# A change to a kernel

A Trainium2 kernel in Tile. Each change is traced through the code before it is run; then its result is given, and at the end why.

## The inputs

From the reference program:

~~~python
D_MODEL = 1024
BATCH = 1
SEQ = 256
DEPTH = 2
DEC_BATCH = 1
DEC_SEQ = 1024
PAST_LEN = 256
GRID_W = 64
EPS = 1e-6
H_A = 8
Q_LORA = 256
KV_LORA = 128
NOPE = 64
ROPE = 32
V_A = 64
D_A = H_A * V_A
ROPE_FREQ = ROPE // 4
ROPE_THETA = 10000.0
Q_BLOCK = 128
H_B = 4
DK_B = 128
DV_B = 128
D_B = H_B * DV_B
CONV_K = 3
CHUNK = 64
D_MIX = D_A + D_B
IN_SIZES = (Q_LORA, KV_LORA, ROPE, D_A, H_B * DK_B, H_B * DK_B, H_B * DV_B, D_B, 2 * H_B, 2 * H_B)
IN_DIM = Q_LORA + KV_LORA + ROPE + D_A + 2 * H_B * DK_B + H_B * DV_B + D_B + 4 * H_B
kernel_name = "hybrid_mla_gdn_diffusion_step"
F32 = jnp.float32
_drawn_inputs = setup_inputs
def setup_inputs(seed: int = 0) -> dict:
    key = jax.random.key(seed)
    ks = jax.random.split(key, 24)
    nrm = lambda k, shape, s: jax.random.normal(k, shape, F32) * s
    dt = jnp.exp(jax.random.uniform(ks[20], (DEPTH, 2, H_B), F32, np.log(1e-3), np.log(1e-1)))
    return {
        "x_prompt": nrm(ks[0], (BATCH, SEQ, D_MODEL), 1.0),
        "x_sample": nrm(ks[1], (DEC_BATCH, DEC_SEQ, D_MODEL), 1.0),
        "cache_ckv": nrm(ks[2], (DEC_BATCH, DEPTH, PAST_LEN, KV_LORA), 1.0),
        "cache_kpe": nrm(ks[3], (DEC_BATCH, DEPTH, PAST_LEN, ROPE), 1.0),
        "state_gdn": nrm(ks[4], (DEC_BATCH, DEPTH, 2, H_B, DK_B, DV_B), 0.1),
        "c": nrm(ks[5], (DEC_BATCH, D_MODEL), 1.0),
        "c_ctx": nrm(ks[6], (D_MODEL,), 1.0),
        "norm_w": 1.0 + nrm(ks[7], (DEPTH, D_MODEL), 0.02),
        "w_ada": nrm(ks[8], (DEPTH, D_MODEL, 3 * D_MODEL), D_MODEL ** -0.5),
        "b_ada": nrm(ks[9], (DEPTH, 3 * D_MODEL), 0.02),
        "w_in": nrm(ks[10], (DEPTH, D_MODEL, IN_DIM), D_MODEL ** -0.5),
        "q_a_norm": 1.0 + nrm(ks[11], (DEPTH, Q_LORA), 0.02),
        "w_qb": nrm(ks[12], (DEPTH, Q_LORA, H_A * (NOPE + ROPE)), Q_LORA ** -0.5),
        "kv_a_norm": 1.0 + nrm(ks[13], (DEPTH, KV_LORA), 0.02),
        "w_kvb": nrm(ks[14], (DEPTH, KV_LORA, H_A * (NOPE + V_A)), KV_LORA ** -0.5),
        "conv_w": nrm(ks[15], (DEPTH, CONV_K, 3 * H_B * DK_B), CONV_K ** -0.5),
        "a_log": jnp.log(jax.random.uniform(ks[16], (DEPTH, 2, H_B), F32, 1.0, 16.0)),
        "dt_bias": dt + jnp.log(-jnp.expm1(-dt)),
        "o_norm": 1.0 + nrm(ks[17], (DEPTH, DV_B), 0.02),
        "w_out": nrm(ks[18], (DEPTH, D_MIX, D_MODEL), D_MIX ** -0.5),
        "final_norm": 1.0 + nrm(ks[19], (D_MODEL,), 0.02),
    }
def setup_inputs(seed=0):
    import zlib
    import numpy as np
    out = dict(_drawn_inputs(seed))
    spreads = {}
    factors = {'cache_ckv': 4.987,
     'cache_kpe': 8.0,
     'q_a_norm': 8.0,
     'o_norm': 6.249,
     'final_norm': 2.829}
    for name, (base, spread) in spreads.items():
        noise = np.random.default_rng([zlib.crc32(name.encode()), seed]).standard_normal(out[name].shape)
        drawn = base * np.exp(spread * noise) if base else spread * noise
        out[name] = __import__('jax').numpy.asarray(drawn.astype(out[name].dtype))
    for name, factor in factors.items():
        out[name] = (out[name] * factor).astype(out[name].dtype)
    return out
~~~

## The kernel

This version passes the check below. Parts that the changes do not touch are left out, as marked.

~~~python
from collections import deque
from contextlib import ExitStack, contextmanager
import numpy as np
import concourse.bass as bass
from concourse import mybir
F32 = mybir.dt.float32
F32R = mybir.dt.float32r
AF = mybir.ActivationFunctionType
ALU = mybir.AluOpType
AX = mybir.AxisListType
PSUM = bass.MemoryType.PSUM
DRAM = bass.MemoryType.DRAM
P = 128
DM = 1024
KD = DM // P
SEQ = 256
NS = 1024
T = SEQ + NS
NT = T // P
PAST = 256
NK = T + PAST
DEPTH = 2
HA = 8
# ... lines 24 to 26 left out
SCALE = 96.0 ** -0.5
BLK = ((0, 256), (256, 512), (768, 512))
TP = T + 2
NEG = -1e30
XB = 6
# ... lines 32 to 43 stand in the diff
    def __init__(self, prio, gen, t):
        self.prio, self.gen, self.t = prio, gen, t
        self.q, self.wait = deque(), None
class Sched:
    CODE = {"PE": 0, "S": 1, "V": 2, "G": 3, "D": 4}
    LAT = (
        {"PE": 0, "S": 197, "V": 196, "G": 200, "D": 200},
        {"PE": 230, "S": 142, "V": 141, "G": 190, "D": 124},
# ... lines 52 to 64 left out
    half = None
# ... lines 66 to 68 left out
        self.flags = set()
        self.t = 0.0
    def add(self, prio, gen):
        Sched.push(lambda: self.th.append(Thread(prio, gen, self.t)))
    def flag(self, name):
        Sched.push(lambda: self.flags.add(name))
# ... lines 75 to 80 left out
    def run(self):
        while self.th:
            best = None
            for t in self.th:
# ... lines 85 to 92 left out
                elif t.wait is None or t.wait in self.flags:
                    r = t.t
                elif t.wait == "bank" and Sched.banks:
                    r = max(t.t, min(Sched.banks))
                else:
                    continue
                if best is None or (r, t.prio) < best[:2]:
                    best = (r, t.prio, t)
            assert best, [(t.gen, t.wait) for t in self.th]
            r, _, t = best
            if t.q:
# ... lines 104 to 110 stand in the diff
            Sched.active = t
            try:
                w = next(t.gen)
# ... lines 114 to 121 left out
    def side(self, prio):
        th, old = Thread(prio, iter(()), self.t), Sched.active
        self.th.append(th)
        Sched.active = th
        yield
        Sched.active = old
    @staticmethod
    def force(op):
        while op in op.thread.q:
# ... lines 131 to 156 left out
    def after(x, eng, slack=0):
# ... lines 158 to 161 left out
    def span(x):
# ... lines 163 to 172 left out
        lo = int(x.offset) % row
        hi = min(lo + sum(a * (b - 1) for a, b in (ap if dram else ap[1:])), row - 1)
        if x.space == PSUM:
            lo, hi = 0, row - 1
# ... lines 177 to 179 left out
class Op:
    def __init__(self, call, eng, ns, outs, ins):
        self.call, self.eng, self.ns = call, eng, ns
        self.outs, self.ins = [Sched.span(x) for x in outs], [Sched.span(x) for x in ins]
        self.thread = Sched.active
        self.half = outs[0].start_partition() if eng == "PE" and int(outs[0].shape[0]) <= 64 else None
# ... lines 186 to 191 left out
    def blocker(self):
        for n, _ in self.outs:
            for y in Sched.pending[n]:
                if y.seq < self.seq and y.thread is not self.thread:
                    return y
        for n, _ in self.ins:
            for y in Sched.pending[n]:
                if y.seq < self.seq and y.thread is not self.thread and n in y.names:
                    return y
    def start(self, slack=0):
        s, g = Sched.clk.get(self.eng, 0.0), self.eng
        for n, sp in self.ins:
# ... lines 204 to 209 left out
        for n, sp in self.outs:
# ... lines 211 to 216 left out
            if isinstance(p, str):
                s = max(s, Sched.after(max(Sched.wr[p]), g, slack), Sched.after(max(Sched.rd[p]), g, slack))
            elif p is not None:
                s = max(s, p)
        return s
    def emit(self):
        s = self.start()
        if self.eng == "PE":
# ... lines 225 to 234 stand in the diff
            Sched.busy.append((s, e))
        if self.eng == "D":
            e = Sched.bw = max(s + 1100, Sched.bw) + self.ns
        Sched.clk[self.eng] = s + self.issue if self.eng == "D" else e
        e = int(e) * 8 + Sched.CODE[self.eng]
        for n, sp in self.ins:
            r = Sched.rd[n]
            for a, b in sp:
                r[a:b] = [max(q, e) for q in r[a:b]]
        for n, sp in self.outs:
# ... lines 245 to 251 left out
class Eng:
    def __init__(self, eng, key):
        self.eng, self.key = eng, key
    def __getattr__(self, name):
        f = getattr(self.eng, name)
        def g(*a, **k):
            aps = [x for x in list(a[1:]) + list(k.values()) if hasattr(x, "start_partition")]
            acc = k.get("accum_out")
# ... lines 260 to 281 left out
    def ns(self, name, a, k, aps):
# ... lines 283 to 312 left out
        self.pool, self.bufs, self.t0 = pool, bufs, Sched.clk.get("PE", 0.0)
    def tile(self, shape, dtype, tag=None, name=None, bufs=None):
        k = dict(name=name)
        p = self.t0
        if tag is not None:
            k["tag"] = tag
            h = Sched.hist.setdefault((id(self), tag), [])
            b = bufs or self.bufs
            if len(h) >= b:
                p = h[-b]
                while Sched.pending.get(p):
                    Sched.force(Sched.pending[p][0])
        if bufs is not None:
            k["bufs"] = bufs
        t = self.pool.tile(shape, dtype, **k)
        Sched.span(t)
        Sched.pred[t.name] = p
        if tag is not None:
            h.append(t.name)
        return t
def body(tc, I, O):
# ... lines 334 to 338 left out
    Sched.banks, Sched.active, Sched.bw = [0.0] * 7, None, 0.0
    Sched.busy.clear()
    def open_pool(stack, name, bufs=1, **k):
        return Pool(stack.enter_context(tc.tile_pool(name=name, bufs=bufs, **k)), bufs)
    PE, V, S, G, SY = Eng(nc.tensor, "PE"), Eng(nc.vector, "V"), Eng(nc.scalar, "S"), Eng(nc.gpsimd, "G"), Eng(nc.sync, "D")
    GD = Eng(nc.gpsimd, "D")
    cp = open_pool(ctx, "cp")
    dp = open_pool(ctx, "dp", space=DRAM)
    pp = open_pool(ctx, "pp", bufs=7, space=PSUM)
    sp = open_pool(ctx, "sp", space=PSUM)
    def bank(name):
        yield "bank"
        Sched.banks.remove(min(Sched.banks))
        t = pp.pool.tile([P, 512], F32, tag="mm", name=name)
        Sched.span(t)
        return t
    def free(t):
        Sched.push(lambda: Sched.banks.append(Sched.after(max(Sched.wr[t.name] + Sched.rd[t.name]), "PE")))
# ... lines 357 to 364 left out
    Sched.spin = lambda: nc.tensor.matmul(spare, ident, ident, start=True, stop=True)
    twos = cp.tile([P, 64], F32, name="twos")
# ... lines 367 to 383 left out
    def late_const():
        for t, nm in ((cwl, "convw"), (tri, "tri"), (maskd, "maskd")):
            SY.dma_start(t, I[nm])
        SY.dma_start(adt.rearrange("p a b c -> p (a b c)"), I["adt"].to_broadcast([P, DEPTH * 16]))
    def late_math():
        V.tensor_scalar(cwh.rearrange("p a b c -> p (a b c)"), cwl.rearrange("p a b c -> p (a b c)"), 0.5, None, op0=ALU.mult)
        S.activation(neg_ea, adt[:, :, 0, :], AF.Exp)
        V.tensor_scalar(neg_ea, neg_ea, -1.0, None, op0=ALU.mult)
        V.tensor_scalar(onw, vecs[:, :, 11:12], 0.5, None, op0=ALU.mult)
    xs = dp.tile([T, DM], F32, name="xs")
    gates_d = dp.tile([8, P, T], F32, name="gates_d")
# ... lines 395 to 401 stand in the diff
    def rsqrt_act(out, in_, scale=1.0, bias=0.0):
        S.activation(out, in_, AF.Ln, scale=scale, bias=bias)
        S.activation(out, out, AF.Exp, scale=-0.5)
    def ada(l, s, half, load, msb):
        c0 = s * DM + half * 512
        pt = None
        for k in range(KD):
            w = yield from load(l, k, c0)
# ... lines 410 to 418 left out
        pt = yield from bank("modtp")
# ... lines 420 to 446 left out
    def emit_h(l, t, x, hh, hl, pool, s2):
# ... lines 448 to 452 left out
        V.tensor_scalar(xn, x, rs, None, op0=ALU.mult)
        yield 0
        for k0 in (0, 4):
            pt = yield from bank("htp")
            pv = pt.rearrange("p (a b) -> p a b", a=4)
# ... lines 458 to 472 left out
    hp = open_pool(ctx, "hp", side="right")
# ... lines 474 to 478 left out
    def mixer(l, hhl):
        sd = Sched()
# ... lines 481 to 489 left out
        thg = lambda: wp.tile([P, 512], F32, tag="thg", name="thg", bufs=2)
# ... lines 491 to 541 left out
            def loads():
                for t in range(2):
                    yield from load_x(t)
                yield from load_w(0, 0)
                yield from load_w(0, 1)
                for t in range(2, XB):
                    yield from load_x(t)
                late_const()
                for t in range(XB, NT):
                    yield from load_x(t)
                yield from load_w(1, 0)
                yield from load_w(1, 1)
            def ada_init():
                n = 0
                def get(l, k, c0):
                    nonlocal n
                    if k:
                        sd.flag(f"wu{n-1}")
                    yield f"lw{n}"
                    n += 1
                    return wq[n - 1]
# ... lines 563 to 611 left out
        def load_thread(names):
# ... lines 613 to 615 left out
            for i0 in range(0, len(tl), 2):
                raws = []
                for qi, half in tl[i0 : i0 + 2]:
                    M = 80 if names[qi] == "misc" else P
# ... lines 620 to 622 left out
                for i, raw in enumerate(raws, i0):
                    qi, half = tl[i]
                    M = 80 if names[qi] == "misc" else P
# ... lines 626 to 679 left out
            rc = wp.tile([P, 2, 4], F32, tag="rc", name="rc", bufs=2)
# ... lines 681 to 736 left out
        def ada_thread():
# ... lines 738 to 742 left out
            def loads():
                for ll, s, half in jobs:
                    for k in range(KD):
                        i = len(wq)
                        if i >= 2:
                            yield f"au{i-2}"
                        w = wp.tile([P, 512], F32, tag="wa", name="wa", bufs=2)
                        c0 = s * DM + half * 512
                        SY.dma_start(w, I["w_ada"][ll, k * P : (k + 1) * P, c0 : c0 + 512])
                        wq.append(w)
                        sd.flag(f"al{i}")
                        yield 0
            def get(l, k, c0):
                nonlocal n
                if n:
                    sd.flag(f"au{n-1}")
                yield f"al{n}"
                n += 1
                return wq[n - 1]
# ... lines 762 to 765 left out
        def w_thread():
            order = ORDER.split()
            need = {'q0': 'misc2', 'lk': 'latq', 'k2': 'latk'}
# ... lines 769 to 771 left out
            acc = {}
# ... lines 773 to 776 left out
            for qi, (cur, bl) in enumerate(steps):
                if l and not qi:
                    continue
                if l == 0 and qi == 0:
                    todo = [(0, (0,)), (1, (0,)), (0, (1,))]
                elif l == 0 and qi == 1:
                    todo = [(1, (1,))]
                else:
                    todo = [(qi, (0, 1))]
                for qj, halves in todo:
                    cur, bl = steps[qj]
                    if cur in need:
                        yield need[cur]
                    M = 80 if cur == "misc" else P
                    for b in bl:
                        c0, n = BLK[b]
                        for half in halves:
# ... lines 794 to 799 left out
                            hi, lo = wtiles[qj, half]
# ... lines 801 to 804 left out
                            if b == bl[-1]:
                                sd.flag(f"rel{qj}.{half}")
                        if half:
                            evq.append((cur, b, c0, n, ps))
                            sd.flag(f"ev{len(evq)-1}")
                if qi == len(steps) - TAIL - 1:
                    sd.add(PR['oa'], open_attn())
            yield 0
# ... lines 813 to 818 stand in the diff
        def s_thread():
            yield "gdn"
            yield "misc"
# ... lines 822 to 825 left out
            SY.dma_start(tab, I["tab"])
# ... lines 827 to 883 left out
            pv = pl[:, 0:80].rearrange("p (a b) -> p a b", a=2)
# ... lines 885 to 907 left out
        hd = {}
# ... lines 909 to 947 left out
            bp = ap.tile([P, 2, NT], F32, tag="bp", name="bp", bufs=2)
# ... lines 949 to 1068 left out
            q2 = ap.tile([P, NT], F32, tag="q2", name="q2", bufs=4)
# ... lines 1070 to 1082 left out
        def g_thread(h):
# ... lines 1084 to 1127 left out
            for n in range(8):
# ... lines 1129 to 1176 left out
                for ci, d, c, samp, last in act:
                    bk = yield from bank("po")
                    po = b4(bk)
# ... lines 1180 to 1184 left out
                for ci, d, c, samp, last in act:
                    po, bk = pos[ci]
# ... lines 1187 to 1205 left out
            for c0 in range(0, T, 256):
                pt = yield from bank("otp")
                gt = ap.tile([P, 256], F32, tag="kpt", name="gt", bufs=2)
                SY.dma_start(gt, gates_d[4 + h, :, c0 : c0 + 256])
                for i in range(2):
                    PE.transpose(pt[:, i * P : (i + 1) * P], oT[:, c0 // P + i, :], ident)
                V.scalar_tensor_tensor(gt, in0=pt[:, :256], scalar=onw[:, l], in1=gt, op0=ALU.mult, op1=ALU.mult)
# ... lines 1213 to 1224 stand in the diff
                PE.transpose(pt[0:32, c * P : (c + 1) * P], ck[:, c, :], ident)
            S.copy(hi[64:96, T:NK], pt[0:32, :PAST])
            V.tensor_tensor(lo[64:96, T:NK], pt[0:32, :PAST], hi[64:96, T:NK].bitcast(F32), op=ALU.subtract)
            free(pt)
            S.copy(hi[64:96, 0:T], x.bitcast(F32))
# ... lines 1230 to 1256 stand in the diff
            pt = yield from bank("cct")
            for c in range(2):
# ... lines 1259 to 1264 stand in the diff
            nonlocal bp
            ws.close()
# ... lines 1267 to 1285 stand in the diff
            for c in "kqv":
                yield f"{c}{HB-1}"
            cs_, sn = [wp.tile([P, T], F32, tag="z", name="rt", bufs=2)[:, 0:NS] for _ in range(2)]
            SY.dma_start(cs_, I["tabq"][0])
            SY.dma_start(sn, I["tabq"][1])
            for g in range(2):
                w = wp.tile([P, 514], F32, tag="thc", name="wpe", bufs=1)[:, 0:512].rearrange("p (a b) -> p a b", a=2)
                SY.dma_start(w, I["w_qpe"][l, g])
                yield 0
                for b, (c0, n) in enumerate(BLK):
                    pts = []
                    for i in range(1 if b == 0 else 2):
                        pt = yield from bank("rp")
                        for k in range(2):
                            PE.matmul(pt[:, :n], w[:, k, i * P : (i + 1) * P], qn[:, k, c0 : c0 + n], start=(k == 0), stop=(k == 1))
                        pts.append(pt)
                        yield 0
                    A = wp.tile([P, 514], F32, tag="yc", name="ra", bufs=2)[:, :n]
                    if b == 0:
                        S.copy(A, pts[0][:, :n])
                    else:
                        B = wp.tile([P, 514], F32, tag="yc", name="rb_", bufs=2)[:, :n]
                        V.tensor_tensor(A, pts[0][:, :n], cs_[:, c0 - SEQ : c0 - SEQ + n], op=ALU.mult)
                        V.tensor_tensor(B, pts[1][:, :n], sn[:, c0 - SEQ : c0 - SEQ + n], op=ALU.mult)
# ... lines 1310 to 1322 stand in the diff
                for c in range(4):
                    PE.matmul(pt[:, c * P : (c + 1) * P], ckv[:, (c0 + c) * P : (c0 + c + 1) * P], wv[:, p * P : (p + 1) * P])
                yield 0
                S.copy(vv[:, c0 : c0 + 4, :], pt.rearrange("p (a b) -> p a b", a=4))
# ... lines 1327 to 1377 stand in the diff
                    yield f"pm{i-PMB}"
                pt = yield from bank("pm")
                for r in range(reps):
                    PE.matmul(pt[:, r * 256 : r * 256 + xn], hi[0:96, (t + r) * P : (t + r + 1) * P], kh[0:96, x0 : x0 + xn])
                with sd.side(PR["red" if h else "red0"]):
                    if reps == 1:
                        V.tensor_reduce(out, pt[:, 0:xn], axis=AX.X, op=ALU.max)
                    else:
                        V.tensor_reduce(out, pt.rearrange("p (a b) -> p a b", a=2), axis=AX.X, op=ALU.max)
                    free(pt)
# ... lines 1388 to 1408 stand in the diff
            PE.transpose(pt[0:NT, 0:P], mx, ident)
            yield 0
            mt = at["mt"]
            S.mul(mt, pt[0:NT, 0:P], -1.0)
            free(pt)
            md = dp.tile([1, T], F32, name=f"mx_d{l}_{h}")
# ... lines 1415 to 1494 stand in the diff
            sd.flag(f"ga{h}.{c0}")
            nfin.append(c0)
            if nfin.count(c0) == HA:
# ... lines 1498 to 1503 stand in the diff
            cx = open_pool(xs_, f"cx{l}", bufs=1)
            yield 0
            for e in range(8):
                hi = cw.tile([P, DM], F32R, tag=f"woh{e}", name=f"woh{e}")
                lo = cw.tile([P, DM], F32R, tag=f"wol{e}", name=f"wol{e}")
                wo.append((hi, lo))
                for hf in range(2):
                    raw = cx.tile([P, 512], F32, tag="wor", name="wor", bufs=8)
                    sl = slice(hf * 512, hf * 512 + 512)
# ... lines 1513 to 1529 left out
        def split_wo(w, e):
            hi, lo, raw = w
            S.copy(hi, raw)
            (V if len(wor) % 2 < VWO else G).tensor_tensor(lo, raw, hi.bitcast(F32), op=ALU.subtract)
        def open_c():
# ... lines 1535 to 1538 left out
            if l == DEPTH - 1:
                cc_["fn"] = hp.tile([P, DM], F32, tag="hh0", name="fn")
                SY.dma_start(cc_["fn"], I["final_norm"].to_broadcast([P, DM]))
            load_gate(2, pc)
            sd.flag("C")
            if l < DEPTH - 1:
                sd.add(6, next_w())
        def load_c():
            for t in range(NT):
                if t == 1:
                    yield f"main{HA-2}"
                    yield f"vv{HA//2-1}"
                    yield f"prep{HA-1}"
                    m1 = hp.tile([P, 4, DM], F32, tag="hh1", name="m1")
                    n1 = hp.tile([P, 2, 8, P], F32R, tag="hl1", name="n1")
                    x, of, cc_["tm"] = m1[:, 0], m1[:, 1].rearrange("p (a b) -> p a b", a=8), m1[:, 2]
                elif t == 2:
                    yield "tm0"
                    yield "C"
                if t >= 3:
                    yield f"fin{t-3}"
                if t != 1:
                    x = cc_[0 if t % 3 == 0 else 1].tile([P, DM], F32, tag="x", name="x", bufs=1 if t % 3 == 0 else 2)
                SY.dma_start(x, (I["x"] if l == 0 else xs)[t * P : (t + 1) * P, :])
# ... lines 1563 to 1566 left out
                    of = pool.tile([P, 8, P], F32, tag="of", name="of")
# ... lines 1568 to 1583 left out
        def fin(t):
# ... lines 1585 to 1596 left out
            else:
# ... lines 1598 to 1601 left out
                for hf in range(2):
                    sl = slice(hf * 512, hf * 512 + 512)
# ... lines 1604 to 1606 left out
        def mm_thread():
            for t in range(NT):
# ... lines 1609 to 1615 left out
                for hf in range(2):
                    pt = yield from bank("wop")
                    cs = slice(hf * 512, hf * 512 + 512)
# ... lines 1619 to 1627 left out
                        tm = cc_[0].tile([P, 512], F32, tag="of", name="tm0")
# ... lines 1629 to 1638 left out
        def next_w():
            yield "ld8"
            raw = cc_[0].tile([P, KD, 80], F32, tag="of", name="nraw")
            SY.dma_start(raw, I["w_misc"][l + 1])
            yield "mm8"
            hi, lo = [cc_[0].tile([P, KD, 80], F32R, tag=f"o{i}", name=f"nw{i}") for i in "hl"]
# ... lines 1645 to 1655 left out
        cs, ps_ = ExitStack(), ExitStack()
# ... lines 1657 to 1688 left out
def layout(inp):
    A = {k: np.asarray(v) for k, v in inp.items()}
    f = np.float32
    R = {}
# ... lines 1693 to 1695 left out
    tiles = [w[:, :, i * P : (i + 1) * P] for i in range(3)]
# ... lines 1697 to 1700 left out
    for nm in ("ga", "gb"):
        for i in range(4):
            tiles.append(w[:, :, off[nm] + i * P : off[nm] + (i + 1) * P])
    R["w_main"] = np.stack([t.reshape(DEPTH, KD, P, P).transpose(0, 2, 1, 3) for t in tiles], axis=1)
    kp = w[:, :, 384:416]
    misc = np.concatenate([kp, kp[:, :, sw], w[:, :, 2976:2992]], axis=2)
    R["w_misc"] = misc.reshape(DEPTH, KD, P, 80).transpose(0, 2, 1, 3)
    wq = A["w_qb"].reshape(DEPTH, 2, P, HA, 96)
    pe = wq[..., 64:].reshape(DEPTH, 2, P, 2, 4, 32)
# ... lines 1710 to 1716 stand in the diff
    R["convw"] = cw.transpose(4, 0, 3, 2, 1).reshape(P, DEPTH, 12, 3)
    col = lambda v, n: v.reshape(DEPTH, n, P).transpose(2, 0, 1)
    R["vecs"] = np.concatenate([col(A["norm_w"], 8), col(A["q_a_norm"], 2), col(A["kv_a_norm"], 1), col(A["o_norm"], 1)], axis=2)
    R["bada"] = A["b_ada"].reshape(DEPTH, 3, KD, P).transpose(3, 0, 1, 2)
    R["cvec"] = np.stack([A["c_ctx"].reshape(KD, P).T, A["c"][0].reshape(KD, P).T], axis=1)
    R["adt"] = np.stack([A["a_log"].reshape(DEPTH, 8), A["dt_bias"].reshape(DEPTH, 8)], axis=1).reshape(1, -1)
    R["final_norm"] = A["final_norm"].reshape(1, DM)
    for k in ("cache_ckv", "cache_kpe", "state_gdn", "w_ada", "w_out"):
        R[k] = A[k]
# ... lines 1726 to 1751 left out
~~~

## The check

Each version is built for the chip and then run in the instruction-level simulator with its race detector on. The run must end, and the outputs must be finite and agree with the reference within bounds. A version can fail by a data race, a semaphore race, a deadlock, NaN or inf, wrong values, a read of memory that it has not written, or a refusal by the build. The simulator fills memory that was never written with NaN and refuses most reads of bytes that still belong to an earlier tile. Tile gives a tile its slot at its first write; tiles of one tag take their slots in the order in which the code first writes them, while other ready work may be reordered; a deadlock over slots is found when the kernel is built. The race detector takes semaphore waits and drains, with what follows from them, as order. Queue order serves between TensorE's matmuls and transposes, except in the row-tile case below; on another engine it does not order a compute instruction's write after an earlier compute instruction's read, whatever the distance. It also counts as data races, when nothing orders them, two engines on one PSUM bank and 32-partition quadrant, reads included; two matmuls from different row tiles of one tiling mode into one bank and quadrant; and two Pool instructions in which different Q7 cores both read or both write the same 16 partitions, the cores being counted from each operand's start partition. A wait on an engine's compute instruction covers its earlier compute instructions. Most reads of SBUF or PSUM bytes last written under another tensor's name are refused, padding included.

## Change 1, to the kernel above

~~~diff
--- before.py
+++ after.py
@@ -32,12 +32,12 @@
 WB = 8
 TAIL = 6
 ORDER = 'misc k0 q0 k1 q1 v0 l0 l1 gb0 lk ga0 k2 q2 v1 k3 q3 v2 v3 gb1 gb2 gb3 ga1 ga2 ga3'
-PR = dict(ada=2.2, w=2.5, e=2.4, load=2.3, s=1, g=2, p=2.1, kp=2.2, q2=2.2, lat=1, oa=2.45, rope=2.44, prep0=3, prep=3, vv=3, main=4, fin=2, ex=4, red=3, red0=3, prec=5, ldc=4.5, mm=5, fc=1)
-VADD = (3, 7, 11)
+PR = dict(ada=2.2, w=2.5, e=2.4, load=2.3, s=1, g=2, p=2.1, kp=2.2, q2=2.2, lat=1, oa=2.45, rope=2.44, proj=2.445, prep0=3, prep=3, vv=3, main=4, fin=2, ex=4, la=2, red=3, red0=3, prec=5, ldc=4.5, mm=5, fc=1)
+VADD = (6,)
 VLAST = 1
 VWO = 0
 PMB = 2
-PACE = (0, 0, 0, 1, 2, 3, 4, 4, 5, 6, 7)
+PVB = 2
 def coff(c):
     return c * P + (2 if c >= 2 else 0)
 class Thread:
@@ -104,7 +104,7 @@
                 if isinstance(t.q[0], Op):
                     self.t = t.t = max(t.t, t.q[0].start())
                 Sched.step(t)
-                while t.q and isinstance(t.q[0], Op) and t.q[0].half and not t.q[0].blocker():
+                while t.q and isinstance(t.q[0], Op) and t.q[0].half is not None and not t.q[0].blocker():
                     Sched.step(t)
                 continue
             t.t, t.wait = r, None
@@ -225,10 +225,13 @@
             n = self.outs[0][0]
             if (self.half is None) != (Sched.half is None):
                 s = max(s, Sched.clk.get("PE", 0.0) + (92 if Sched.half is None else 200))
-            if self.half is not None:
-                if Sched.half not in (None, (n, self.half)) and Sched.half[0] == n:
-                    self.ns = 8
-            Sched.half = None if self.half is None else (n, self.half)
+            if self.half is None:
+                Sched.half = None
+            elif Sched.half and Sched.half[0] == n and self.half not in Sched.half[1]:
+                self.ns = 8
+                Sched.half[1].add(self.half)
+            else:
+                Sched.half = (n, {self.half})
         e = s + self.ns
         if self.eng == "PE":
             Sched.keep_warm(s)
@@ -395,7 +398,9 @@
     qn_d = dp.tile([P, 2, T], F32, name="qn_d")
     ckv_d = dp.tile([P, T], F32, name="ckv_d")
     kpe_d = dp.tile([32, T], F32, name="kpe_d")
-    qpe_d = dp.tile([2, P, T], F32, name="qpe_d")
+    qpe_d = dp.tile([2, P, 2, T], F32, name="qpe_d")
+    kx_d = dp.tile([HA // 2, P, 2, NK], F32, name="kx_d")
+    qx_d = dp.tile([HA // 2, P, 2, T], F32, name="qx_d")
     o_d = dp.tile([8, P, T], F32, name="o_d")
     gate_d = dp.tile([DEPTH, 2, DM], F32, name="gate_d")
     wz_d = [dp.tile([2, NT, P * P + P], F32, name=f"wz_d{i}") for i in range(2)]
@@ -813,6 +818,7 @@
             sd.flag("W")
             yield "evac"
             yield "rope1"
+            yield "proj"
             if l == 0:
                 yield "ada"
             open_rest()
@@ -1213,12 +1219,12 @@
                 free(pt)
                 SY.dma_start(o_d[4 + h, :, c0 : c0 + 256], gt)
             sd.flag(f"done{h}")
-        Kt, Q, vvt, at = [], [], {}, {}
+        Kt, Qh, Ql, vvt, at = [], [], [], {}, {}
         def pe_rows(s):
             hi, lo = Kt[s]
             x = lo[64:96, 0:T]
             SY.dma_start(x.bitcast(F32), kpe_d)
-            ck = bp.tile([P, 2, 32], F32, tag="pe", name="ck", bufs=3) if s else at["ck"]
+            ck = bp.tile([P, 2, 32], F32, tag="pe", name="ck", bufs=4) if s else at["ck"]
             SY.dma_start(ck, I["cache_kpe"][0, l].rearrange("(c p) f -> p c f", p=P))
             pt = yield from bank("ckt")
             for c in range(2):
@@ -1230,27 +1236,57 @@
             G.tensor_tensor(x, x.bitcast(F32), hi[64:96, 0:T].bitcast(F32), op=ALU.subtract)
             G.memset(hi[96:97, :].bitcast(F32), 1.0)
             G.memset(lo[96:97, :].bitcast(F32), 0.0)
-            G.memset(Q[s][1][96:97, :].bitcast(F32), 0.0)
-            yield 0
+            G.memset(Ql[s][96:97, :].bitcast(F32), 0.0)
+            yield 0
+        def split(x, n):
+            i = at["evn"] = at.get("evn", -1) + 1
+            ev = at["ev"][i % 2]
+            S.copy(ev[:, 0, :n], x)
+            (V if x.space == PSUM else G).tensor_tensor(ev[:, 1, :n], x, ev[:, 0, :n].bitcast(F32), op=ALU.subtract)
+            return ev[:, :, :n].bitcast(F32)
+        def proj():
+            ckv, qn = at["ckv"], at["qn"]
+            for p in range(HA // 2):
+                hw = at["hw"][p % 2]
+                for k0 in range(0, NK, 512):
+                    pt = yield from bank("kp")
+                    PE.matmul(pt, hw[:, 2, :], ckv[:, k0 : k0 + 512])
+                    yield 0
+                    SY.dma_start(kx_d[p, :, :, k0 : k0 + 512], split(pt, 512))
+                    free(pt)
+                for c0, n in BLK:
+                    pt = yield from bank("qp")
+                    for k in range(2):
+                        PE.matmul(pt[:, :n], hw[:, k, :], qn[:, k, c0 : c0 + n], start=(k == 0), stop=(k == 1))
+                    yield 0
+                    SY.dma_start(qx_d[p, :, :, c0 : c0 + n], split(pt[:, :n], n))
+                    free(pt)
+                if p + 2 < HA // 2:
+                    SY.dma_start(hw, I["w_hd"][l, p + 2])
+                yield 0
+                sd.flag(f"proj{p}")
+            sd.flag("proj")
         def open_attn():
             t1 = hp.tile([P, 4096], F32, tag="hh1", name="at1")
             t2 = hp.tile([P, 4096], F32R, tag="hl1", name="at2")
             t3 = hp.tile([P, 2048], F32R, tag="hh0", name="at3")
             t4 = hp.tile([P, 2048], F32, tag="hl0", name="at4")
             ckv, qn = t1[:, 0:NK], t1[:, NK:].rearrange("p (a b) -> p a b", a=2)
-            o = T + 256
-            small = t4[:, T:o]
-            at.update(ckv=ckv, qn=qn, qr=t4[:, 0:T], hw=[t4[:, o + 192 * i : o + 192 * i + 192].rearrange("p (a b) -> p a b", a=3) for i in range(2)])
+            small, hw = t4[:, 0:256], t4[:, 1280:2048]
+            at.update(ckv=ckv, qn=qn, hw=[hw[:, 384 * i : 384 * i + 384].rearrange("p (a b) -> p a b", a=3) for i in range(2)])
+            at["ev"] = [t4[:, 256:1280].bitcast(F32R).rearrange("p (a b) -> p a b", a=2), ap.tile([P, 2, 512], F32R, tag="ev", name="ev", bufs=1)]
             at["mx"] = [small[:, 10 * i : 10 * i + 10] for i in range(2)]
             at["mp"] = [small[:, 32 + 24 * i : 56 + 24 * i].rearrange("p (a b) -> p a b", a=8) for i in range(2)]
             at["mt"] = small[0:NT, 128:256]
             Kt.append((t2[:, 0:NK], t3[:, 0:NK]))
-            Q.append((t2[:, NK : NK + T], t2[:, NK + T : NK + 2 * T]))
+            Qh.append(t2[:, NK : NK + T])
+            Ql.append(t2[:, NK + T : NK + 2 * T])
+            for i in range(2):
+                SY.dma_start(at["hw"][i], I["w_hd"][l, i])
             SY.dma_start(ckv[:, 0:T], ckv_d)
             SY.dma_start(qn, qn_d)
-            o += 192
-            cc = t4[:, o : o + 256].rearrange("p (a b) -> p a b", a=2)
-            at["ck"] = t4[:, o + 256 : o + 320].rearrange("p (a b) -> p a b", a=2)
+            cc = thg()
+            cc, at["ck"] = [cc[:, a:b].rearrange("p (a b) -> p a b", a=2) for a, b in ((0, 256), (256, 320))]
             SY.dma_start(cc, I["cache_ckv"][0, l].rearrange("(c p) f -> p c f", p=P))
             sd.add(PR["rope"], rope())
             yield 0
@@ -1259,6 +1295,8 @@
                 PE.transpose(pt[:, c * P : (c + 1) * P], cc[:, c, :], ident)
             V.tensor_copy(ckv[:, T:NK], pt[:, :PAST])
             free(pt)
+            sd.add(PR['proj'], proj())
+            sd.add(PR['prep0'], loads(0))
             yield from pe_rows(0)
             sd.add(PR['prep0'], prep(0))
         def open_rest():
@@ -1267,19 +1305,22 @@
             bp = open_pool(bs, f"b{l}", bufs=1, side="right")
             t5 = hp.tile([P, 4096], F32R, tag="hh2", name="at5")
             t6 = hp.tile([P, 4096], F32R, tag="hl2", name="at6")
-            f6 = t6[:, NK:].bitcast(F32)
+            f6, qn = t6[:, NK:].bitcast(F32), at["qn"].rearrange("p a b -> p (a b)")
             at["ga"] = [f6[:, 0:640], f6[:, 640:1280]]
-            at["ob"] = [bp.tile([P, 512], F32, tag=f"ob{i}", name=f"ob{i}") for i in range(2)]
+            at["ob"], at["rc"] = [[qn[:, x + 512 * i : x + 512 * i + 512] for i in range(2)] for x in (0, 1024)]
+            at["pe0"] = qn[:, 2048:2304].rearrange("p (a b) -> p a b", a=2)
             wv = at["wv"] = bp.tile([P, 512], F32, tag="wv", name="wv")
             SY.dma_start(wv, I["w_v"][l])
             Kt.append((t5[:, 0:NK], t6[:, 0:NK]))
-            Q.append((t5[:, NK : NK + T], t5[:, NK + T : NK + 2 * T]))
+            Qh.extend([t5[:, NK : NK + T], t6[:, NK + T : NK + 2 * T]])
+            Ql.append(t5[:, NK + T : NK + 2 * T])
             for h in range(HA):
                 if h:
+                    sd.add(PR['prep'], loads(h))
                     sd.add(PR['prep'], prep(h))
                 if h % 2 == 0:
                     sd.add(PR['vv'], vproj(h // 2))
-                sd.add(PR['main'], main(h))
+            sd.add(PR['main'], main())
             sd.add(PR['prec'], pre_c())
         def rope():
             qn = at["qn"]
@@ -1310,13 +1351,13 @@
                         G.tensor_tensor(A, A, B, op=ALU.add)
                     for pt in pts:
                         free(pt)
-                    SY.dma_start(qpe_d[g, :, c0 : c0 + n], A)
+                    SY.dma_start(qpe_d[g, :, :, c0 : c0 + n], split(A, n))
                     yield 0
                 sd.flag(f"rope{g}")
         def vproj(p):
             ckv, wv = at["ckv"], at["wv"]
             if p:
-                yield f"prep{2*p}"
+                yield f"main{2*p-2}"
             vv = vvt[p] = bp.tile([P, NK // P, P], F32, tag="vv", name="vv", bufs=2)
             for c0 in (0, 4, 8):
                 pt = yield from bank("vp")
@@ -1327,51 +1368,34 @@
                 free(pt)
             yield 0
             sd.flag(f"vv{p}")
+        def loads(h):
+            s, p, g = h % 2, h // 2, h // 4
+            rows, pe = slice(64 * s, 64 * s + 64), slice(32 * (h % 4), 32 * (h % 4) + 32)
+            kh, kl, qh, ql = *Kt[s], Qh[h % 3], Ql[s]
+            if h >= 3:
+                yield f"main{h-3}"
+            yield f"rope{g}"
+            SY.dma_start(qh[64:96].bitcast(F32), qpe_d[g, pe, 0])
+            yield f"proj{p}"
+            SY.dma_start(qh[0:64].bitcast(F32), qx_d[p, rows, 0])
+            for i, (a, b, after) in enumerate(((0, 256, "m{}.0"), (256, 768, "m{}.4"), (768, 1280, "m{}.8"), (1280, NK, "main{}"))):
+                if h >= 2:
+                    yield after.format(h - 2)
+                SY.dma_start(kh[0:64, a:b].bitcast(F32), kx_d[p, rows, 0, a:b])
+                sd.flag(f"kk{h}.{i}")
+            SY.dma_start(ql[64:96].bitcast(F32), qpe_d[g, pe, 1])
+            SY.dma_start(ql[0:64].bitcast(F32), qx_d[p, rows, 1])
+            SY.dma_start(kl[0:64].bitcast(F32), kx_d[p, rows, 1])
+            yield 0
+            sd.flag(f"hd{h}")
         def prep(h):
             s = h % 2
-            ckv, qn = at["ckv"], at["qn"]
             if h:
                 yield f"prep{h-1}"
-            if h >= 2:
-                yield f"main{h-2}"
             if h == 1:
                 yield from pe_rows(1)
-            hw = at["hw"][s]
-            SY.dma_start(hw, I["w_hd"][l, h])
-            yield f"rope{h//4}"
-            SY.dma_start(at["qr"][64:96, :], qpe_d[h // 4, 32 * (h % 4) : 32 * (h % 4) + 32, :])
-            kh, kl = Kt[s]
-            for k0 in (0, 768):
-                pt = yield from bank("kp")
-                for j in range(2):
-                    PE.matmul(pt[64 * j : 64 * j + 64, :384], hw[:, 2, :], ckv[:, k0 + 384 * j : k0 + 384 * j + 384])
-                yield 0
-                for j in range(2):
-                    S.copy(kh[0:64, k0 + 384 * j : k0 + 384 * j + 384], pt[64 * j : 64 * j + 64, :384])
-                for j in range(2):
-                    sl = slice(k0 + 384 * j, k0 + 384 * j + 384)
-                    V.tensor_tensor(kl[0:64, sl], pt[64 * j : 64 * j + 64, :384], kh[0:64, sl].bitcast(F32), op=ALU.subtract)
-                free(pt)
-                yield 0
-            hi, lo = Q[s]
+            kh, hi = Kt[s][0], Qh[h % 3]
             mx, mp = at["mx"][s], at["mp"][s]
-            def qproj(bl):
-                pt = yield from bank("qp")
-                for j, b in enumerate(bl):
-                    c0, n = BLK[b]
-                    for k in range(2):
-                        PE.matmul(pt[64 * j : 64 * j + 64, :n], hw[:, k, :], qn[:, k, c0 : c0 + n], start=(k == 0), stop=(k == 1))
-                yield 0
-                for j, b in enumerate(bl):
-                    c0, n = BLK[b]
-                    S.copy(at["qr"][0:64, c0 : c0 + n], pt[64 * j : 64 * j + 64, :n])
-                free(pt)
-                for b in bl:
-                    c0, n = BLK[b]
-                    q = at["qr"][0:96, c0 : c0 + n]
-                    S.copy(hi[0:96, c0 : c0 + n], q)
-                    G.tensor_tensor(lo[0:96, c0 : c0 + n], q, hi[0:96, c0 : c0 + n].bitcast(F32), op=ALU.subtract)
-                yield 0
             def mxp(t, x0, xn, out, reps=1):
                 i = at["pm"] = at.get("pm", -1) + 1
                 if i >= PMB:
@@ -1388,21 +1412,18 @@
                     sd.flag(f"pm{i}")
                 yield 0
             def pace(i):
-                if h:
-                    yield f"m{h-1}.{PACE[i]}"
+                yield f"kk{h}.{i}"
+                if h >= 2:
+                    yield ("m{0}.1", "m{0}.6", "m{1}.0", "m{1}.2")[i].format(h - 2, h - 1)
             yield from pace(0)
-            yield from qproj((0,))
             yield from mxp(0, 0, 256, mx[:, 0:2], 2)
-            for b in (1, 2):
-                if b == 1:
-                    yield from pace(1)
-                    yield from qproj((1, 2))
-                for t in range(4 * b - 2, 4 * b + 2, 2):
-                    for q in (t, t + 1):
-                        yield from pace(5 * b - 3 + q - (4 * b - 2))
-                        for i, x0 in enumerate((256, 768)):
-                            yield from mxp(q, x0, 512, mp[:, q - 2, i : i + 1])
-                    yield from mxp(t, 1280, 256, mp[:, t - 2 : t, 2], 2)
+            for i, x0 in enumerate((256, 768)):
+                yield from pace(i + 1)
+                for q in range(2, NT):
+                    yield from mxp(q, x0, 512, mp[:, q - 2, i : i + 1])
+            yield from pace(3)
+            for t in range(2, NT, 2):
+                yield from mxp(t, 1280, 256, mp[:, t - 2 : t, 2], 2)
             V.tensor_reduce(mx[:, 2:NT], mp, axis=AX.X, op=ALU.max)
             yield 0
             pt = yield from bank("mxt")
@@ -1415,80 +1436,106 @@
             SY.dma_start(md.rearrange("o (t f) -> (o t) f", f=P), mt)
             SY.dma_start(hi[96:97, :].bitcast(F32), md)
             yield 0
+            yield f"hd{h}"
             sd.flag(f"prep{h}")
-        def main(h):
-            s, p, e = h % 2, h // 2, h % 2
-            if h:
-                yield f"main{h-1}"
-            if h >= 2:
-                yield f"ga{h-2}.0"
-                yield f"ga{h-2}.{SEQ}"
-            yield f"prep{h}"
-            yield f"vv{p}"
-            (kh, kl), (qh, ql) = Kt[s], Q[s]
-            vv = vvt[p]
-            ga = at["ga"][s]
-            rows = slice(64 * e, 64 * e + 64)
-            for x in range(2):
-                SY.dma_start(ga[64 * x : 64 * x + 64, 0:P], gates_d[p, rows, x * P : (x + 1) * P])
-                SY.dma_start(ga[64 * x : 64 * x + 64, P:640], gates_d[p, rows, SEQ + x * 512 : SEQ + (x + 1) * 512])
-            for kts, c0, n, g0 in ((range(0, 2), 0, P, 0), (range(2, NK // P), SEQ, 512, P)):
-                po = yield from bank("po")
-                def pv(kt, pe):
-                    for x in range(2):
-                        PE.matmul(po[64 * x : 64 * x + 64, :n], vv[:, kt, rows], pe[:, x, :n], start=(kt == kts[0]), stop=(kt == kts[-1]))
-                prev = acc = None
-                for kt in kts:
-                    if kts[0]:
-                        sd.flag(f"m{h}.{kt-2}")
-                    if acc is None:
-                        pe = acc = bp.tile([P, 2, 512], F32, tag="pe0", name="pe0", bufs=2)
-                    else:
-                        pe = bp.tile([P, 2, 512], F32, tag="pe", name="pe", bufs=3)
-                    for x in range(2):
-                        if n < 512 and x:
-                            continue
-                        w = 2 * n if n < 512 else n
-                        sp = yield from bank("sp")
-                        cs = slice(c0 + x * n, c0 + x * n + w)
-                        for i, (a, q) in enumerate(((kh, qh), (kh, ql), (kl, qh))):
-                            PE.matmul(sp[:, :w], a[0:97, kt * P : (kt + 1) * P], q[0:97, cs], start=(i == 0), stop=(i == 2))
-                        with sd.side(PR["ex"]):
-                            if n < 512:
-                                S.activation(pe[:, :, :n], sp[:, :w].rearrange("p (a b) -> p a b", a=2), AF.Exp, scale=SCALE)
-                            else:
-                                S.activation(pe[:, x, :], sp, AF.Exp, scale=SCALE)
-                            free(sp)
-                        yield 0
-                    if prev:
-                        pv(*prev)
-                        if prev[0] > kts[0]:
+        def main():
+            todo, done = [], []
+            def pv(n):
+                sums = [b for b in done if b["age"]]
+                for b in list(done):
+                    b["age"] += 1
+                    if b in sums:
+                        done.remove(b)
+                for x in todo[:n]:
+                    b, kt = x["b"], x["kt"]
+                    yield f"vv{b['h']//2}"
+                    if kt == b["kts"][0]:
+                        b["po"] = yield from bank("po")
+                for b in sums:
+                    b["pd"] = yield from bank("pd")
+                for x in todo[:n]:
+                    b, kt, m = x["b"], x["kt"], x["b"]["n"]
+                    for y in range(2):
+                        PE.matmul(b["po"][64 * y : 64 * y + 64, :m], vvt[b["h"] // 2][:, kt, b["rows"]], x["pe"][:, y, :m], start=(kt == b["kts"][0]), stop=(kt == b["kts"][-1]))
+                for b in sums:
+                    for y in range(2):
+                        PE.matmul(b["pd"][64 * y : 64 * y + 64, : b["n"]], twos, b["acc"][:, y, :])
+                yield 0
+                for b in sums:
+                    sd.add(PR["fin"], finish(b))
+                for x in todo[:n]:
+                    b, kt, m = x["b"], x["kt"], x["b"]["n"]
+                    if kt > b["kts"][0]:
+                        last = kt == b["kts"][-1]
+                        with sd.side(PR["la" if last else "ex"]):
+                            (V if last and VLAST or kt in VADD else G).tensor_tensor(b["acc"], b["acc"], x["pe"][:, :, :m], op=ALU.add)
+                        if last:
+                            done.append(b)
+                del todo[:n]
+            for h in range(HA):
+                s, p, e = h % 2, h // 2, h % 2
+                need = [f"prep{h}"] + ([f"ga{h-2}.0", f"ga{h-2}.{SEQ}"] if h >= 2 else [])
+                if todo and not sd.flags.issuperset(need):
+                    yield from pv(len(todo))
+                    yield 0
+                for x in need:
+                    yield x
+                kh, kl, qh, ql = *Kt[s], Qh[h % 3], Ql[s]
+                ga = at["ga"][s]
+                rows = slice(64 * e, 64 * e + 64)
+                for x in range(2):
+                    SY.dma_start(ga[64 * x : 64 * x + 64, 0:P], gates_d[p, rows, x * P : (x + 1) * P])
+                    SY.dma_start(ga[64 * x : 64 * x + 64, P:640], gates_d[p, rows, SEQ + x * 512 : SEQ + (x + 1) * 512])
+                for kts, c0, n, g0 in ((range(0, 2), 0, P, 0), (range(2, NK // P), SEQ, 512, P)):
+                    blk = dict(age=0, h=h, kts=kts, c0=c0, n=n, rows=rows, ga=ga[:, g0 : g0 + n])
+                    for kt in kts:
+                        if kts[0]:
+                            sd.flag(f"m{h}.{kt-2}")
+                        if kt == kts[0]:
+                            pe = bp.tile([P, 2, 512], F32, tag="pe0", name="pe0", bufs=2) if kt else at["pe0"]
+                            blk["acc"] = pe[:, :, :n]
+                        else:
+                            pe = bp.tile([P, 2, 512], F32, tag="pe", name="pe", bufs=4)
+                        for x in range(2):
+                            if n < 512 and x:
+                                continue
+                            w = 2 * n if n < 512 else n
+                            sp = yield from bank("sp")
+                            cs = slice(c0 + x * n, c0 + x * n + w)
+                            for i, (a, q) in enumerate(((kh, qh), (kh, ql), (kl, qh))):
+                                PE.matmul(sp[:, :w], a[0:97, kt * P : (kt + 1) * P], q[0:97, cs], start=(i == 0), stop=(i == 2))
                             with sd.side(PR["ex"]):
-                                (V if kt in VADD else G).tensor_tensor(acc[:, :, :n], acc[:, :, :n], prev[1][:, :, :n], op=ALU.add)
-                        yield 0
-                    prev = (kt, pe)
-                pv(*prev)
-                (V if VLAST else G).tensor_tensor(acc[:, :, :n], acc[:, :, :n], prev[1][:, :, :n], op=ALU.add)
-                sd.add(PR['fin'], finish(h, po, acc, n // P, c0, n, ga[:, g0 : g0 + n]))
-                yield 0
-            sd.flag(f"main{h}")
-        def finish(h, po, acc, m, c0, n, ga):
+                                if n < 512:
+                                    S.activation(pe[:, :, :n], sp[:, :w].rearrange("p (a b) -> p a b", a=2), AF.Exp, scale=SCALE)
+                                else:
+                                    S.activation(pe[:, x, :], sp, AF.Exp, scale=SCALE)
+                                free(sp)
+                            yield 0
+                        todo.append(dict(b=blk, kt=kt, pe=pe))
+                        if len(todo) > PVB:
+                            yield from pv(PVB)
+                            yield 0
+                sd.flag(f"main{h}")
+            while todo or done:
+                yield from pv(len(todo))
+                yield 0
+        def finish(b):
+            h, c0, n, ga, po, pd = (b[q] for q in ("h", "c0", "n", "ga", "po", "pd"))
             p, e = h // 2, h % 2
             i = at["n"] = at.get("n", -1) + 1
             if i >= 2:
                 yield f"ob{i-2}"
-            pd = yield from bank("pd")
-            for x in range(2):
-                PE.matmul(pd[64 * x : 64 * x + 64, :n], twos, acc[:, x, :n])
-            yield 0
-            ob = at["ob"][i % 2]
-            V.reciprocal(ob[:, :n], pd[:, :n])
+            ob, rc = at["ob"][i % 2], at["rc"][i % 2]
+            V.tensor_tensor(ob[:, :n], po[:, :n], ga, op=ALU.mult)
+            free(po)
+            S.copy(rc[:, :n], pd[:, :n])
             free(pd)
             yield 0
-            G.tensor_tensor(ob[:, :n], ga, ob[:, :n], op=ALU.mult)
-            yield 0
-            V.tensor_tensor(ob[:, :n], po[:, :n], ob[:, :n], op=ALU.mult)
-            free(po)
+            for x in range(0, n, P):
+                V.reciprocal(rc[:, x : x + P], rc[:, x : x + P])
+                yield 0
+            G.tensor_tensor(ob[:, :n], ob[:, :n], rc[:, :n], op=ALU.mult)
+            yield 0
             for x in range(2):
                 SY.dma_start(o_d[p, 64 * e : 64 * e + 64, c0 + x * n : c0 + (x + 1) * n], ob[64 * x : 64 * x + 64, :n])
             sd.flag(f"ob{i}")
@@ -1498,6 +1545,8 @@
                 sd.flag(f"attn{c0}")
         def pre_c():
             yield f"done{HB-1}"
+            yield "proj"
+            yield "rope1"
             gs.close()
             cw = open_pool(cs, f"cw{l}", bufs=1)
             xs_ = ExitStack()
@@ -1710,7 +1759,8 @@
     pe = np.concatenate([pe.reshape(DEPTH, 2, P, 2, P), pe[..., sw].reshape(DEPTH, 2, P, 2, P)], axis=-1)
     R["w_qpe"] = pe.transpose(0, 3, 2, 1, 4)
     wkv = A["w_kvb"].reshape(DEPTH, P, HA, 128)
-    R["w_hd"] = np.concatenate([wq[..., :64].transpose(0, 3, 2, 1, 4), wkv[..., :64].transpose(0, 2, 1, 3)[:, :, :, None]], axis=3)
+    hd = np.concatenate([wq[..., :64].transpose(0, 3, 2, 1, 4), wkv[..., :64].transpose(0, 2, 1, 3)[:, :, :, None]], axis=3)
+    R["w_hd"] = hd.reshape(DEPTH, HA // 2, 2, P, 3, 64).transpose(0, 1, 3, 4, 2, 5).reshape(DEPTH, HA // 2, P, 3, P)
     R["w_v"] = wkv[..., 64:].reshape(DEPTH, P, 512)
     cw = A["conv_w"].reshape(DEPTH, 3, 3, HB, P)
     cw = cw[:, :, [1, 0, 2]]
~~~

### Trace

1. Hunks in order.
 - Constants: `PR`, `VADD`, `PVB` (replaces `PACE`).
 - Scheduler: `half is not None`, and the half-array cost model.
 - DRAM: `qpe_d` gains a hi/lo axis; `kx_d` and `qx_d` are new.
 - The thread that calls `open_rest` also waits for `"proj"`.
 - `pe_rows`: `ck` bufs 3 to 4, `Ql[s]`.
 - New `split` and `proj`; `open_attn` re-lays t4 and puts `cc`/`ck` in a `thg` tile.
 - `open_rest`: `ob`, `rc` and `pe0` become views of `at["qn"]`; a third `Qh` sits in t6.
 - `rope` writes split pairs; `vproj` waits on `main{2p-2}`.
 - New `loads`, a reduced `prep`, one `main()` with deferred PV, a new `finish`.
 - `pre_c` waits on `proj` and `rope1`; `w_hd` is packed by head pairs.

2. Layout of t4 (2048 columns): `small` 0:256, `ev[0]` 256:1280, `hw` 1280:2048 as two 384-column tiles of [P,3,128]. The sum is 2048, with no overlap. `w_hd` is now [DEPTH, 4, P, 3, 128], so `I["w_hd"][l, i]` is [P,3,128] and matches. Closed.

3. `split` and DRAM shapes. `ev[:, :, :n]` is [P,2,n], and `kx_d[p, :, :, k0:k0+512]` is [P,2,512]; k0 is 0, 512, 1024, covering NK = 1536. The subtract runs on VectorE for a PSUM source and on GpSimd for SBUF. The Trainium skill's PSUM page says GpSimd cannot touch PSUM; `V if x.space == PSUM else G` respects that.

4. `loads(h)` against readers of K. For h = 2, slot 0 holds head 0's keys. Columns 0:256 are rewritten after `m0.0`, set at kt = 2, when kts 0 and 1 have been issued. Columns 256:768 follow `m0.4` (kt = 6, so kts 2 to 5 issued), 768:1280 follow `m0.8` (kt = 10), and the rest follow `main0`. `kl` and `ql` come after that. `qh` uses h % 3 and waits on `main{h-3}`. Each reader is issued before the overwrite, and Tile adds the semaphores. Row 96 of `Qh[2]` is written by the `md` DMA before `prep{h}`. Closed.

5. t6: `f6` starts at NK, and `ga` takes 1280 columns of it; `Qh[2]` is t6[NK+T : NK+2T], ending at 1536 + 2560 = 4096. Disjoint from `ga`. Closed.

6. Deferred PV. `todo` reaches 3, `pv(2)` runs and leaves 1. The last kt of a block goes into `done` with age 0; the next call makes it 1; the call after that issues `pd` and adds `finish`. Head h has 12 tiles, about 6 calls, so head h-2 is finished before head h needs `ga{h-2}`. The tail `while todo or done` drains the rest. Could `vv` for p = 2 take slot 0 too early? It waits on `main2`; by then `todo` holds only head 2's tiles, so heads 0 and 1 have issued their PV reads. Closed.

7. The qn region. `qn` is t1[:, 1536:4096], 2560 columns. The new views are `ob` 0:1024, `rc` 1024:2048, `pe0` 2048:2304 of it. `rope` and `proj` are the readers of qn shown, and `open_rest` waits for `rope1` and `proj`, so the start of the reuse is ordered.

8. The end of that reuse. t1 is `hp.tile([P, 4096], F32, tag="hh1", name="at1")`, and `hp` is opened with bufs = 1. Who takes `hh1` next? `load_c`, unchanged at t == 1: after `main{HA-2}` = `main6`, `vv3` and `prep7` it calls `m1 = hp.tile([P, 4, DM], F32, tag="hh1", name="m1")` and loads x into `m1[:, 0]`; `of` and `tm` are other parts of m1. Formerly t1 held only `ckv` and `qn`, last read by `vproj(3)` and `prep(7)`, so these three flags covered it; `ob` and the first `pe0` tiles were in `bp`.

9. Do the flags cover the new users? `main6` is set after head 6's scores; head 6's last PV, its `finish` and all of head 7 come later. Head 7's block 0 writes `at["pe0"]` by the exp activation, and `finish` for heads 6 and 7 writes `ob` and `rc` and reads `ob` in the `o_d` DMA. Of these, at least head 7's block-1 `finish` accesses t1 after m1 has been requested, and none of the three flags waits for it. So m1's first write is traced while t1 still has accessors to come.

10. What follows from it? A tile's release depends on all its accessors, so m1 gets the `hh1` slot only after head 7's last `finish` has read `ob`. The `Sched` class does not foresee this: `Pool.tile` forces only ops already pending on t1, and `Sched.pred` sees only accesses issued so far. Is there a chain from m1 back to head 7's finish? `finish` for block 0 of head 7 sets `ga7.0` and makes the eighth entry in `nfin` for c0 = 0, hence `attn0`; that happens early in head 7's block 1, which still has most of its ten kts to go. Token tile t = 1 lies within the first 256 tokens, so its output work can then be traced: `of` into m1, the split into n1, and a `bank("wop")` matmul. The exact waits of `load_c` and `mm_thread` are left out.

11. Banks all share tag `"mm"` with 7 slots, and tiles of one tag are first written in code order. A t = 1 `wop` tile cannot be written until m1 is filled; m1 waits for the release of t1; t1 waits for head 7's block-1 `finish`; that needs `sp` and `pd` banks traced after `wop`. The first writes of those `sp` tiles stand behind `wop`. The cycle closes. It needs only that some t = 1 matmul be traced before head 7's last bank, and the unchanged gate at `main6` exists to start tile 1 that early.

12. A second, smaller place: `cc` and `at["ck"]` share one `thg` tile, of two buffers that others of tag `thg` also take. `ck` is read in `pe_rows(0)`, after a `bank("ckt")` wait. A later `thg` tile requested in between could have to wait for that read; whether bank order could close a cycle there depends on lines left out, so this stays open.

13. `pre_c` now waits on `proj` and `rope1` before `gs.close()`, which covers the added `ev` use in `ap`, provided `gs` is that pool's stack. Operand legality in `finish`: `po` with SBUF `ga` on VectorE is one PSUM input; `S.copy` reads PSUM; the GpSimd multiply has SBUF operands only. Closed.

14. Weighing: the arithmetic, column ranges and flags of the new head pipeline close. The remaining fault is the lifetime of t1, whose `ob`, `rc` and `pe0` outlive the gate on m1. Tile's release rule turns it into a wait rather than an overwrite, and work traced behind m1 that head 7 needs can make that wait circular. The forecast is a slot deadlock found when the kernel is built; the left-out waits are the main doubt.

Verdict before the run: it deadlocks (chance of passing: 13 in 100).

### Result

The version deadlocked.

~~~text
DeadlockException: Deadlock detected!
Tile m1_10611 (needed by I-10613, InstDMACopy from kernel.py::264) is waiting for a slot of tag 'hh1' of pool 'hp' (bufs=1); all of that tag's slots are held by at1_6487.
If the tiles on a line above must be live at the same time, raise bufs= for their tag or give some of them another tag.
  line 1798, in kernel: with tile.TileContext(nc) as tc:
~~~

## Trying a fix

Steps 8 to 11 found it: m1_10611, first written by I-10613, needs the one `hh1` slot that at1_6487 holds through `ob`, `rc` and `pe0`. The repair must put every `finish` before m1; returning the buffers to `bp` needs room that nothing printed guarantees.

~~~diff
--- before.py
+++ after.py
@@ -1597,4 +1597,6 @@
                 if t == 1:
                     yield f"main{HA-2}"
+                    yield f"ob{2*HA-2}"
+                    yield f"ob{2*HA-1}"
                     yield f"vv{HA//2-1}"
                     yield f"prep{HA-1}"
~~~

Sixteen `finish` calls take numbers 0 to 15, and each waits for the one two earlier, so `ob14` and `ob15` follow all uses of `ob`, `rc` and `pe0`; `vv3` covers `ckv`. Head 7 waits on no printed output-stage flag, so the gate should end. Main risks: `open_c` may close `bp` too early in left-out lines, the `thg` tile holding `ck` may be released too early, or a race in the new pipeline may have been hidden by the build failure. Chance of passing: 66 in 100.

The patched version passed the check.

The run confirms that gating m1 on `ob14` and `ob15` ends the deadlock; the patched version was not run on a chip. The patch cures the fault for the check. It gives up starting tile 1 during head 7. "The repair must put every `finish` before m1" is too strong: moving the late buffers out of t1, which the try itself weighs, could also serve. The forecast's remarks on `open_c` and the `thg` release guess at left-out lines.

## Why change 1 failed

By the Tile rule, a tile's release depends on all its accessors, so a flag that covers only some of them does not free the slot. Before the change t1 held `ckv` and `qn`, whose last printed readers `vv{HA//2-1}` and `prep{HA-1}` covered, while `ob` and `pe0` stood in `bp`; that protected the unchanged gate. The return leg from m1 to head 7 is not named by the message; likely, traced work of token tile 1 stands in front of something head 7 needs.

On a chip. The build stops while the instructions are being ordered, so no program exists and nothing reaches a chip.

The trace in hindsight. The forecast was right, and steps 8 to 10 decided it. Step 10 is wrong on one distance: with `PVB = 2` and the `age` test, head 7's block 0 gets its `finish` only in the `pv` call after kt = 6, so at most five of block 1's ten kts remain, not most of them; its argument needs only that some remain. Step 11's return leg through `wop` and the `"mm"` banks rests on left-out lines of `load_c` and `mm_thread`; "The cycle closes" is surer than the message, which names no bank. Its remark on why the `main6` gate exists is a guess. Step 12's doubt about `thg` caused no failure: the patched version keeps `cc` and `at["ck"]` in that tile and passed. Step 13's `gs` also rests on left-out lines.

To carry over. When a change places longer-lived buffers as views inside an existing tile, check each later `tile()` that takes its slot: the flags that gated it covered the old readers and may not cover the new ones.
